# A change to a kernel

A Trainium2 kernel in raw Bass. Each change is traced through the code before it is run; then its result is given, and at the end why.

## The inputs

From the reference program:

~~~python
D_MODEL = 1024
BATCH = 1
SEQ = 256
DEPTH = 1
N_HEADS_A = 8
N_KV_HEADS_A = 2
HEAD_DIM_A = 64
IDX_HEADS = 8
IDX_DIM = 64
TOPK_MAX = 256
Q_BLOCK = 128
CONV_CH = 512
CONV_WIDTH = 31
N_MEM = 256
MEM_HEADS = 4
MEM_HEAD_DIM = 128
N_BRANCHES = 3
N_GROUPS = 4
EXPERTS_PER_GROUP = 8
N_EXPERTS = N_GROUPS * EXPERTS_PER_GROUP
TOP_K_INNER = 2
D_FF_EXPERT = 256
ROPE_THETA = 10000.0
EPS = 1e-6
SPLIT_SIZES = (
    N_HEADS_A * HEAD_DIM_A,
    N_KV_HEADS_A * HEAD_DIM_A,
    N_KV_HEADS_A * HEAD_DIM_A,
    IDX_HEADS * IDX_DIM,
    IDX_DIM,
    IDX_HEADS,
    2 * CONV_CH,
    MEM_HEADS * MEM_HEAD_DIM,
    N_BRANCHES * D_MODEL,
)
IN_COLS = sum(SPLIT_SIZES)
DEPTH_2 = 2
HEAD_DIM = 64
MIX_WIDTH = D_MODEL
ATT_Q_HEADS = (MIX_WIDTH // 2) // HEAD_DIM
ATT_KV_HEADS = 2
ATT_GROUP = ATT_Q_HEADS // ATT_KV_HEADS
ATT_WIDTH = ATT_Q_HEADS * HEAD_DIM
ATT_KV_WIDTH = ATT_KV_HEADS * HEAD_DIM
WINDOW = 128
BLOCK = 128
RWKV_HEADS = (MIX_WIDTH // 4) // HEAD_DIM
N_MOD = 9
def setup_inputs(seed=0):
    out = dict(first_inputs(seed))
    for name, value in second_inputs(seed + 1).items():
        if name != "x":
            out[name + "_2"] = value
    return out
def setup_inputs(seed=0):
    import zlib
    import numpy as np
    out = dict(_drawn_inputs(seed))
    spreads = {}
    factors = {'b_gate': 8.0,
     'ln_b': 4.933,
     'g_mem': 3.443,
     'g_qm': 8.0,
     'g_km': 3.572,
     'b_re': 8.0,
     'att_q_gain_2': 7.604,
     'att_k_gain_2': 7.569,
     'att_sinks_2': 12.271,
     'rwkv_w_w2_2': 8.0,
     'rwkv_a0_2': 3.63,
     'rwkv_a_w2_2': 4.054,
     'rwkv_k_k_2': 2.67,
     'rwkv_gn_w_2': 3.482,
     'rwkv_gn_b_2': 21.868}
    for name, (base, spread) in spreads.items():
        noise = np.random.default_rng([zlib.crc32(name.encode()), seed]).standard_normal(out[name].shape)
        drawn = base * np.exp(spread * noise) if base else spread * noise
        out[name] = __import__('jax').numpy.asarray(drawn.astype(out[name].dtype))
    for name, factor in factors.items():
        out[name] = (out[name] * factor).astype(out[name].dtype)
    return out
~~~

## The kernel

This version passes the check below. Parts that the changes do not touch are left out, as marked.

~~~python
import math
from contextlib import ExitStack
from dataclasses import dataclass
import numpy as np
import concourse.bass as bass
from concourse import mybir
P = 128
D = 1024
KD = D // P
T = 256
NT = T // P
EPS = 1e-6
# ... lines 13 to 28 left out
ADA_COLS = 512
ADA_CHUNKS = 9 * D // ADA_COLS
KB = 256
DECAY_C = math.exp(-0.5)
KK_SHIFT = 24
def _constants():
# ... lines 35 to 66 left out
    parts = dict(eye=eye, ones=ones, small=small, half=half, rot=rot, dup0=dup0, dup1=dup1, cos=cos,
                 sin=sin, causal0=causal0, causal1=causal1, window1=window1, strict=strict, incl=incl,
                 reset=reset, before=(p[:, None] < p[None, :]).astype(np.float32),
                 iota=np.tile(p.astype(np.float32), (P, 1)), **{f"level{n}": v for n, v in enumerate(levels)})
# ... lines 71 to 74 left out
    return np.ascontiguousarray(np.concatenate(list(parts.values()), axis=1)), where
# ... lines 76 to 81 left out
SEMAPHORES = {
# ... lines 83 to 95 left out
    "act_step": "a step of its own chain", "params_more": "parameter columns of block 2, taps and biases", "params": "parameter columns", "c_act": "silu(c)",
    "sq": "four chunks of squares", "rs": "reciprocal norms", "ki_sq": "squares of the index key",
    "qka_sq": "squares of attention queries and key", "qkm_sq": "squares of memory queries and keys",
    "rl_ready": "rectified index logits", "glu_in": "conv value and gate", "att_exp": "exponentials and sums",
    "att_pT": "transposed probabilities", "oa_ready": "sparse attention output", "om_ready": "memory attention output",
    "swa_ready": "window attention output", "ob_ready": "conv branch output", "router_exp": "the router's exponentials",
    "silu_ready": "silu of a gate block", "praw_ready": "RWKV projections", "lora_in": "low-rank inputs",
    "sw_ready": "decay and rate sigmoids", "kk_sq": "squares of the removal key", "att_sq": "squares of q and k",
    "w_ready": "decay products", "sconv_in": "short conv inputs", "m1_ready": "first half of a doubling",
    "r_ready": "a chunk's right-hand side", "yc_sq": "squares of the centred output",
    "kdup_ready": "keys on both partition halves",
    "uhi_ready": "the high part of half of a unit's up weights", "dhi_ready": "that of its down weights",
    "gt_hi": "a step's turned activations, high part (or whole, for a gathered tile)",
    "hg_high": "the high part of a chunk of the gathered h", "y_copied": "half of a group's output, on chip",
# ... lines 110 to 116 stand in the diff
    "rs_used": "the reciprocal norms are used", "ki_normed": "index key, normed", "idx_roped": "index queries and key",
    "qka_normed": "queries and key, normed", "rl_used": "rectified logits are used", "qa_roped": "queries, rotated",
    "ka_roped": "key, rotated", "dsa_mask": "the mask of selected keys", "qkm_normed": "memory queries and keys, normed",
    "conv_y": "convolution output", "att_max": "scaled scores and their maxima", "att_p": "probabilities",
    "yc_ready": "centred output", "yn_ready": "scaled output", "merged": "gated sum of the branches",
    "x_ready": "a chunk of the residual", "x_ready_pe": "the last residual", "router_max": "the groups' maximum",
    "router_top2": "the two best experts' logits", "goh_ready": "each token's group, one-hot",
    "ids_ready": "the groups in the order of work", "perm_ready": "the gathering matrices",
    "cin_ready": "combine weights within a token's group", "cg_ready": "those of the gathered tokens",
    "phi_ready": "the high part of a slab of a split projection", "plo_ready": "and its low part",
    "gut": "a step's hidden activations", "ada_step": "one of eight parts of an adaLN chunk added",
    "ada_ready": "four adaLN columns", "state_ready": "the recurrent state",
    "pm_ready": "token-shifted projections", "kk_raw": "removal key before its norm", "cs_ready": "summed log decays",
    "kk_sum": "its clamped squared norm", "bonus_in": "r k r_k", "rwkv_in": "the recurrence's operands",
    "att_normed": "q and k, normed", "off_ready": "off-diagonal blocks", "solve_ready": "the inverses",
    "u_ready": "a chunk's solution", "y_ready": "the output on chip", "mix_ready": "RWKV output",
    "conv_ready": "short convolution's output",
# ... lines 134 to 140 stand in the diff
    kind: str
    group: int
    x: int
# ... lines 144 to 148 left out
    def split(self):
# ... lines 150 to 203 left out
def build(nc, a, out, dbg=None):
    F = mybir.dt.float32
# ... lines 206 to 211 left out
    with ctx:
        def sb(name, shape):
            return ctx.enter_context(nc.sbuf_tensor(name, shape, F))
        S = {name: ctx.enter_context(nc.semaphore(name)) for name in SEMAPHORES}
# ... lines 216 to 228 left out
        lora_g = sb("lora_g", [P, LAYERS, T])
        c_act = sb("c_act", [P, KD])
        modg = sb("modg", [P, LAYERS * 6, KD])
# ... lines 232 to 237 stand in the diff
        silu_at = nc.sbuf_base
        silu = sb("silu", [P, 2, T])
        gu = sb("gu", [P, 2, T])
# ... lines 241 to 246 left out
        region_at = (nc.sbuf_base + 31) // 32 * 32
        region = sb("region", [P, region_n])
        bank = [ctx.enter_context(nc.psum_tensor(f"bank{i}", [P, 512], F)) for i in range(8)]
        def C(name, lo=0, hi=None):
            at, w = CW[name]
            return const[:, at + lo:at + (w if hi is None else hi)]
# ... lines 253 to 275 left out
        def parts_at(name, shape, offset):
            return nc.alloc_sbuf_tensor_at(name, [P, *shape], FR, offset=offset)
        def over(name, view, shape=(SLAB,)):
            return parts_at(name, shape, region_at + 4 * (view.offset - region[:, 0:1].offset))
        slab_low = [parts_at(f"slab_low{n}", [SLAB], slab_at + 4 * SLAB * n) for n in range(SLOTS)]
        def zone(at, n):
            return region[:, at:at + n]
        def split_zone(name, at, shape):
            return parts_at(name, shape, region_at + 4 * at)
        d_raw = [zone(8 * KB * x, SLAB) for x in range(2)]
        d_low = [split_zone(f"d_low{x}", 8 * KB * x, [SLAB]) for x in range(2)]
        d_hi = [split_zone(f"d_hi{x}", (16 + 8 * x) * KB, [SLAB]) for x in range(2)]
# ... lines 288 to 300 stand in the diff
        ffn_ada = [zone((72 + 4 * x) * KB, 2 * ADA_COLS) for x in range(4)]
        gT_hi = [parts_at(f"gT_hi{b}", [2, T], silu_at + 4096 * b) for b in range(2)]
        gT_lo = [parts_at(f"gT_lo{b}", [2, T], silu_at + 4096 * b + 2048) for b in range(2)]
        gT_few = [nc.alloc_sbuf_tensor_at(f"gT_few{b}", [P, 2, P], F, offset=silu_at + 4096 * b)
# ... lines 305 to 335 left out
        def col(name, j=0, layer=None):
            tile, at, _ = par_at(name, layer)
            return tile[:, at + j:at + j + 1]
# ... lines 339 to 345 left out
        def route(name, t, n):
            at = ROUTE[name][0]
            return rscratch[:, t, at:at + n]
# ... lines 349 to 396 left out
        UNITS, SLOTS_OF = plan()
# ... lines 398 to 408 left out
        def place(s):
# ... lines 410 to 418 left out
        GROUPS = [(t, h) for t in range(NT) for h in (0, 1, 4, 5)]
        MEM_GROUPS = [(t, h) for t in range(NT) for h in (0, 2)]
# ... lines 421 to 426 left out
        def _(pe):
            w = Seen()
            n_slab = [0]
            def mm(o, lhsT, rhs, start=False):
                return nc.tensor.matmul(o, lhsT, rhs, start=start, stop=True, skip_group_check=True)
            def product(consumer):
                n = len(ring)
                if n >= RING:
                    who, k = ring[n - RING]
                    if who:
                        pe.wait_ge(S["read_by_" + who], k)
                b = n % RING
                ring.append((consumer, sum(r == consumer for r, _ in ring) + 1))
                (for_act if consumer == "act" else for_dve).append(b)
                return bank[b]
# ... lines 442 to 454 left out
            def transpose(o, in_, last=None):
                k = in_.shape[0]
                return nc.tensor.transpose(o, in_, C("eye")[0:k, 0:k])
# ... lines 458 to 461 left out
            def projection(rhs, nblocks, consumer, kc=KD, k=16, first=None, per_slab=None):
                per = per_slab or SLAB // (kc * P)
                here = {}
                def block(b):
# ... lines 466 to 469 left out
                    for j in range(kc):
                        if first and b == 0:
                            pe.wait_ge(S[first], w(first))
# ... lines 473 to 483 left out
            def project_split(blocks, w_hi, x_hi, x_lo, paced=False):
                for b in blocks:
                    if b % 2 == 0:
                        hi, lo = split_slab(b // 2, w_hi)
                    if paced and b == 0:
                        places = [product("act")[:, 0:T] for _ in range(2)]
                        for kc in range(KD):
                            pe.wait_ge(S["h_split"], w("h_split"))
# ... lines 492 to 510 left out
            def norm_sum(kc=KD):
                ps = product("act")
                for j in range(kc):
                    if j % 2 == 0:
                        pe.wait_ge(S["sq"], w("sq"))
                    m = mm(ps[:, 0:T], C("ones"), sq[:, j, :], j == 0)
                m.then_inc(S["for_act"], 1)
            def pair_sum(src, mat="half", consumer="act"):
                ps = product(consumer)
                n = src.shape[-1] if len(src.shape) == 2 else 2 * T
                mm(ps[:, 0:n], C(mat), src, True).then_inc(S["for_" + consumer], 1)
# ... lines 522 to 603 left out
            def bank_free(s, seg):
# ... lines 605 to 610 left out
                elif unit.split:
                    pe.wait_ge(S["gt_lo"], low_steps(old))
# ... lines 613 to 616 left out
            def ada_add(s, add, seg):
# ... lines 618 to 621 left out
                for b in range(4):
                    m = mm(o[:, T + b:T + b + 1], acc[:, b * P:(b + 1) * P], C("ones")[:, 0:1], True)
                summed[s] = n + 1
                return m
            def turn_step(s, add):
                o = place(s)
# ... lines 628 to 632 left out
                m.then_inc(S["tr_done"], 1)
            def ffn_sum(s, add, seg):
                if add is not None:
# ... lines 636 to 646 stand in the diff
                    m.then_inc(S["bank_done"], 1)
            def down_split(unit, first, middle=None, last=False):
                b = unit.u % 2
                pe.wait_ge(S["dlo_ready"], split_units(unit.u))
                pe.wait_ge(S["gt_lo"], low_steps(unit.steps[-1]))
                hi = d_hi[d_hi_of(unit)][:, :].rearrange("p (j d) -> p j d", j=2)
                lo = d_low[b][:, :].rearrange("p (j d) -> p j d", j=2)
                for j in range(2):
                    for d in range(KD):
                        o, c = bank[4 + d // 2][:, (d % 2) * T:(d % 2 + 1) * T], slice(d * P, (d + 1) * P)
                        mm(o, hi[:, j, c], gT_hi[b][:, j, :], first and j == 0 and d % 2 == 0)
# ... lines 658 to 680 left out
            def scatter(i):
                pe.wait_ge(S["y_copied"], 2 * i)
                for d in range(KD):
                    m = mm(bank[4 + d // 2][:, (d % 2) * T:(d % 2 + 1) * T], y_few[:, d * P:(d + 1) * P],
# ... lines 685 to 688 left out
            def down(unit, middle=None):
                if unit.split:
# ... lines 691 to 694 left out
            def moe():
                quiet()
                members = [u for u in UNITS if u.seg == 0]
# ... lines 698 to 709 stand in the diff
                        if kc == 3 and s == unit.steps[-1]:
                            m.then_inc(S["half_mid"], 1)
                        if kc == KD - 1:
                            m.then_inc(S["up_done"], 1)
# ... lines 714 to 720 stand in the diff
                down(members[-1])
                scatter(N_GROUP - 1)
                while len(ring) % RING:
                    ring.append((None, 0))
            def ffn(seg):
# ... lines 726 to 729 left out
                for unit, j, s, pending in SLOTS_OF[seg][:-1]:
# ... lines 731 to 733 left out
                    if s == s0:
                        for kc in range(KD):
                            pe.wait_ge(S["h_split"], w("h_split"))
# ... lines 737 to 806 left out
            mm(ps[:, 0:52], C("ones")[0:1, :], brow[0:1, :], True).then_inc(S["for_act"], 1)
# ... lines 808 to 872 left out
            both = [(own, g) for g in range(len(GROUPS))] + [(mem, g) for g in range(len(MEM_GROUPS))]
            for i in range(len(both) + 2):
# ... lines 875 to 885 left out
                if 1 <= i <= len(both):
                    (_, turn, _), g = both[i - 1]
                    turn(g)
                if i >= 2:
                    (_, _, output), g = both[i - 2]
                    output(g)
            pe.wait_ge(S["om_ready"], w("om_ready"))
            project(B1["om"], KD, "dve", kc=4)
# ... lines 894 to 914 stand in the diff
            for n, (mat, t, c) in enumerate((("ones", 0, 0), ("ones", 1, 0), ("before", 0, 1), ("ones", 0, 2),
# ... lines 916 to 922 stand in the diff
                for n, i in enumerate(group):
                    for t in range(NT):
                        m = transpose(ps[:, n * T + t * P:n * T + (t + 1) * P], perm[:, t, i * P:(i + 1) * P])
                m.then_inc(S["for_act"], 1)
            pe.wait_ge(S["cin_ready"], w("cin_ready"))
            ps = product("dve")
            for i in range(N_GROUP - 1):
                for t in range(NT):
                    m = mm(ps[:, i * 8:(i + 1) * 8], perm[:, t, i * P:(i + 1) * P], route("cin", t, 8),
# ... lines 932 to 934 left out
            for l in range(LAYERS):
                for part in range(2):
# ... lines 937 to 1076 left out
                    parts = [V["o"][:, j, :] for j in range(4)] + [V["yr"][:, j, :] for j in range(2)] \
# ... lines 1078 to 1110 left out
        def _(act):
# ... lines 1112 to 1123 left out
            def read(ins):
                ins.then_inc(S["read_by_act"], 1)
# ... lines 1126 to 1129 left out
            def evac(dst, src_cols=None, func=ACT.Copy, shape=None, **kw):
                ps = take()
                src = ps[:, 0:src_cols or T]
                if shape:
                    src = src.rearrange("p (a b) -> p a b", a=shape)
                read(nc.scalar.activation(dst, src, func, **kw))
            def rsqrt_of(ps_ap, dst, scale, bias, sem=None):
# ... lines 1137 to 1142 left out
                act.wait_ge(S["read_by_act"], w.n["read_by_act"])
# ... lines 1144 to 1147 left out
            def squares(src, dst=None):
                for x in range(0, src.shape[1], 2):
                    nc.scalar.activation(sq[:, x:x + 2, :], src[:, x:x + 2, :], ACT.Square)\
                        .then_inc(S["sq"], 1)
            def norm(glu_next=False, parts=None, shift=None):
                tables(LNEXP)
                for x in range(0, KD, 2):
                    act.wait_ge(S["x_ready"], w("x_ready", 2))
                    nc.scalar.activation(sq[:, x:x + 2, :], xT[:, x:x + 2, :], ACT.Square).then_inc(S["sq"], 1)
                rsqrt_of(take()[:, 0:T], rsB[:, 0:T], 1.0 / D, C("small", 0, 1), "rs")
                if glu_next:
                    split_h(shift=shift)
                else:
                    split_h(parts)
                    split_slab(mix_hi, 2)
            def attention(groups, sc, pr, pT, o, mem=False, sink=None):
# ... lines 1164 to 1178 left out
                def turned(g):
# ... lines 1180 to 1182 left out
                    act.wait_ge(S["read_by_act"], w.n["read_by_act"])
# ... lines 1184 to 1196 left out
            def attend(groups, sc, pr, pT, o, sem, **kw):
                exps, turned, output = attention(groups, sc, pr, pT, o, **kw)
# ... lines 1199 to 1204 left out
                act.wait_ge(S["read_by_act"], w.n["read_by_act"])
                act.sem_inc(S[sem], 1)
            def up_high(h):
# ... lines 1208 to 1212 left out
                nc.scalar.activation(w_hi[h % 3][:, :], slab[slot][:, :], ACT.Copy).then_inc(S["uhi_ready"], 1)
            def down_high(unit):
# ... lines 1215 to 1219 left out
                nc.scalar.activation(d_hi[x][:, :], d_raw[b], ACT.Copy).then_inc(S["dhi_ready"], 1)
            low_slabs = iter(low_used)
            def split_slab(w_hi, k):
                slot, there = next(low_slabs)
                act.wait_ge(S[f"slab{slot}_in"], there)
                nc.scalar.activation(w_hi[k % 3][:, :], slab[slot][:, :], ACT.Copy).then_inc(S["phi_ready"], 1)
            def split_h(h_hi=h_hi, shift=None):
                for j in range(KD):
# ... lines 1228 to 1232 left out
                    ins.then_inc(S["h_high"], 1)
            def silu_of(s):
# ... lines 1235 to 1237 left out
                nc.scalar.activation(act_s, place(s)[:, 0:T], ACT.Silu).then_inc(S["silu_ready"], 1)
            def moe():
                tables(SILU)
                members = [u for u in UNITS if u.seg == 0]
                def turned_high(s):
# ... lines 1243 to 1247 left out
                    src = place(s)[:, 0:T].rearrange("p (a b) -> p a b", a=2)
                    dst = gT_hi[b][:, :, t * P:(t + 1) * P] if unit.split else gT_few[b][:, :, :]
                    nc.scalar.activation(dst, src, ACT.Copy).then_inc(S["gt_hi"], 1)
                def copy_y(i):
                    act.wait_ge(S["down_done"], next(u.u for u in members if u.group == i and u.x == 7) + 1)
                    if i > 1:
                        act.wait_ge(S["scattered"], i - 1)
# ... lines 1255 to 1261 stand in the diff
                for unit, t, s, pending in SLOTS_OF[0]:
                    for x in pending:
                        silu_of(x)
                    if unit is None:
                        tables(LNEXP)
                    if unit is not None and t == 0:
                        up_high(unit.halves[0] + 2)
                        if unit is not members[0] and UNITS[unit.u - 1].split:
# ... lines 1270 to 1278 left out
            def ffn(seg, chained):
# ... lines 1280 to 1282 left out
                def hidden_high(s):
# ... lines 1284 to 1287 left out
                    nc.scalar.activation(gT_hi[b][:, j, :], gu_f[s % 2], ACT.Copy).then_inc(S["gt_hi"], 1)
# ... lines 1289 to 1313 left out
            act.wait_ge(S["read_by_act"], w.n["read_by_act"])
# ... lines 1315 to 1318 left out
            act.wait_ge(S["read_by_act"], w.n["read_by_act"])
# ... lines 1320 to 1325 left out
            act.wait_ge(S["read_by_act"], w.n["read_by_act"])
# ... lines 1327 to 1332 left out
            act.wait_ge(S["read_by_act"], w.n["read_by_act"])
            nc.scalar.activation(sq[:, 0, :], B1["ki"], ACT.Square).then_inc(S["ki_sq"], 1)
# ... lines 1335 to 1341 left out
            act.wait_ge(S["read_by_act"], w.n["read_by_act"])
            act.sem_inc(S["params_more"], 1)
            nc.scalar.activation(sq[:, 1:5, :], B1["qa"], ACT.Square)
            nc.scalar.activation(sq[:, 5, :], B1["ka"], ACT.Square).then_inc(S["qka_sq"], 1)
# ... lines 1346 to 1349 left out
            for g, (t, h) in enumerate(GROUPS):
# ... lines 1351 to 1357 left out
                act.wait_ge(S["read_by_act"], w.n["read_by_act"])
# ... lines 1359 to 1364 left out
            act.wait_ge(S["read_by_act"], w.n["read_by_act"])
# ... lines 1366 to 1373 left out
            act.wait_ge(S["read_by_act"], w.n["read_by_act"])
            nc.scalar.activation(sq[:, 0:4, :], B1["qm"], ACT.Square)
            nc.scalar.activation(sq[:, 4:8, :], B1["km"], ACT.Square).then_inc(S["qkm_sq"], 1)
# ... lines 1377 to 1405 left out
            both = [(own, g) for g in range(len(GROUPS))] + [(mem, g) for g in range(len(MEM_GROUPS))]
            for i in range(len(both) + 2):
# ... lines 1408 to 1410 left out
                if 1 <= i <= len(both):
                    (_, turned, _), g = both[i - 1]
                    turned(g)
                if i >= 2:
                    (_, _, output), g = both[i - 2]
                    output(g)
                if i == len(GROUPS) + 1 or i == len(both) + 1:
                    act.wait_ge(S["read_by_act"], w.n["read_by_act"])
                    act.sem_inc(S["oa_ready" if i == len(GROUPS) + 1 else "om_ready"], 1)
            act.wait_ge(S["merged"], 1)
            norm(glu_next=True)
            act.wait_ge(S["router_max"], w("router_max"))
            for t in range(NT):
                m = nc.scalar.activation(route("ge", t, 4), route("lg", t, 4), ACT.Exp, bias=route("ngmax", t, 1),
                                         accum_out=route("gsum", t, 1))
# ... lines 1426 to 1441 stand in the diff
                shift = lambda s, l=l: (lambda j: ada[:, 72 * l + 3 * s * 8 + j:72 * l + 3 * s * 8 + j + 1])
                norm(glu_next=True, shift=shift(0))
# ... lines 1444 to 1447 left out
                norm(parts=m_hi)
                for b in range(8):
                    evac(V["praw"][:, b, 1:1 + T])
                    if b % 2 and b < 6:
                        split_slab(mix_hi, b // 2 + 3)
                act.wait_ge(S["read_by_act"], w.n["read_by_act"])
# ... lines 1454 to 1470 left out
                act.wait_ge(S["read_by_act"], w.n["read_by_act"])
# ... lines 1472 to 1474 left out
                nc.scalar.activation(sq[:, 0:2, :], V["kk"], ACT.Square).then_inc(S["kk_sq"], 1)
                nc.scalar.activation(sq[:, 2:6, :], V["q"], ACT.Square)
                nc.scalar.activation(sq[:, 6, :], V["k"], ACT.Square).then_inc(S["att_sq"], 1)
# ... lines 1478 to 1499 left out
                act.wait_ge(S["read_by_act"], w.n["read_by_act"])
                act.sem_inc(S["kdup_ready"], 1)
                exps, turned, output = attention(GROUPS, V["sc"], V["pr"], V["pT"], V["o"], sink=l)
                for lev in range(6):
                    for g in range(2):
                        evac(V["M1"][:, g, :], 512)
                        act.wait_ge(S["read_by_act"], w.n["read_by_act"])
# ... lines 1507 to 1512 left out
                    if SHORT_FIRST + lev < 6:
                        evac(short[SHORT_FIRST + lev])
                        if SHORT_FIRST + lev == 5:
                            act.wait_ge(S["read_by_act"], w.n["read_by_act"])
                            act.sem_inc(S["sconv_in"], 1)
                for c4 in range(4):
                    evac(V["R"], T)
                    act.wait_ge(S["read_by_act"], w.n["read_by_act"])
# ... lines 1521 to 1527 left out
                act.wait_ge(S["read_by_act"], w.n["read_by_act"])
                act.sem_inc(S["swa_ready"], 1)
                act.wait_ge(S["yc_ready"], w("yc_ready"))
                nc.scalar.activation(sq[:, 0:2, :], V["W"], ACT.Square).then_inc(S["yc_sq"], 1)
                rsqrt_of(take()[:, 0:512], rsB[:, 0:512], 1.0 / 64, C("small", 1, 2), "rs")
                act.wait_ge(S["mix_ready"], l + 1)
                first = next(u for u in UNITS if u.seg == 2 + 2 * l)
# ... lines 1535 to 1541 left out
            act.wait_ge(S["read_by_act"], w.n["read_by_act"])
# ... lines 1543 to 1547 left out
        def _(dve):
# ... lines 1549 to 1557 left out
            def step(ins):
                ins.then_inc(S["dve_step"], 1)
                w("dve_step")
# ... lines 1561 to 1565 left out
            def norm(src, gain, dst, sem="hn", bias=None, split=False, hi=h_hi, lo=h_lo):
                dve.wait_ge(S["rs"], w("rs"))
                for j in range(KD + 3):
                    if j < KD:
                        ins = V_.scalar_tensor_tensor(dst[:, j, :], src[:, j, :], gain(j), rsB[:, 0:T],
                                                      ALU.mult, ALU.mult)
                        if bias is None:
                            ins.then_inc(S[sem], 1)
                        else:
                            step(ins)
                    if bias is not None and 1 <= j <= KD:
                        later(1 if j < KD else 0)
                        V_.tensor_scalar(dst[:, j - 1, :], dst[:, j - 1, :], bias(j - 1), None, ALU.add)\
                            .then_inc(S[sem], 1)
                    if j == KD:
                        dve.wait_ge(S[sem], w(sem, KD))
                        dve.sem_inc(S["rs_used"], 1)
                    if split and j >= 3:
# ... lines 1584 to 1589 stand in the diff
                    if j < KD:
                        V_.scalar_tensor_tensor(hT[:, j, :], xT[:, j, :], gain(j), rsB[:, 0:T], ALU.mult, ALU.mult)\
                            .then_inc(S["hn"], 1)
# ... lines 1593 to 1595 left out
                    if j >= 2:
                        dve.wait_ge(S["h_high"], w("h_high"))
                        V_.scalar_tensor_tensor(h_lo[:, j - 2, :], hT[:, j - 2, :], shift(j - 2),
                                                h_hi[:, j - 2, :].bitcast(F), ALU.add, ALU.subtract)\
                            .then_inc(S["h_split"], 1)
# ... lines 1601 to 1672 left out
            def ada_piece(seg, p):
# ... lines 1674 to 1677 left out
                for k in range(2):
                    kc, part = 2 * q + k, places[r][:, k * ADA_COLS:(k + 1) * ADA_COLS]
# ... lines 1680 to 1695 left out
            def add_output(seg, gate, name, k):
                for x in range(4):
# ... lines 1698 to 1706 left out
                    for d in (2 * x, 2 * x + 1):
                        V_.scalar_tensor_tensor(xT[:, d, :], bank[4 + x][:, (d % 2) * T:(d % 2 + 1) * T], gate(d),
                                                xT[:, d, :], ALU.mult, ALU.add).then_inc(S["x_ready"], 1)
                dve.wait_ge(S["x_ready"], w("x_ready", KD))
            def moe():
                members = [u for u in UNITS if u.seg == 0]
                def hidden(s):
# ... lines 1714 to 1720 left out
                    V_.scalar_tensor_tensor(gu_s, act_s, c, place(s)[:, T:2 * T], ALU.mult, ALU.mult)\
                        .then_inc(S["gut"], 1)
                def turned_low(s):
                    unit = unit_of(s)
                    if not unit.split:
# ... lines 1726 to 1729 left out
                    V_.tensor_tensor(gT_lo[b][:, :, cols], place(s)[:, 0:T].rearrange("p (a b) -> p a b", a=2),
                                     gT_hi[b][:, :, cols].bitcast(F), ALU.subtract).then_inc(S["gt_lo"], 1)
                def copy_y(i):
                    dve.wait_ge(S["down_done"], next(u.u for u in members if u.group == i and u.x == 7) + 1)
                    if i > 1:
# ... lines 1735 to 1743 stand in the diff
                    use, add = ada_slot(0, s)
                    for x in pending:
                        hidden(x)
                    if unit is not None and t == 0:
                        up_low(unit.halves[0] + 2)
                        if unit is not members[0] and UNITS[unit.u - 1].split:
# ... lines 1750 to 1763 left out
            def ffn(seg, gate, chained, mixer=None):
                members = [u for u in UNITS if u.seg == seg]
                s0 = members[0].steps[0]
                def hidden(s):
                    dve.wait_ge(S["silu_ready"], s + 1)
                    if s - 2 >= s0:
                        dve.wait_ge(S["gt_lo"], low_steps(s - 2))
                    V_.tensor_tensor(gu_f[s % 2], act_s, place(s)[:, T:2 * T], ALU.mult).then_inc(S["gut"], 1)
                def hidden_low(s):
# ... lines 1773 to 1775 left out
                    V_.tensor_tensor(gT_lo[b][:, j, :], gu_f[s % 2], gT_hi[b][:, j, :].bitcast(F), ALU.subtract)\
                        .then_inc(S["gt_lo"], 1)
# ... lines 1778 to 1803 left out
            def modulation(l, parts):
                at = 72 * l
                dve.wait_ge(S["ada_ready"], ada_before(1 + 2 * l if 0 in parts else 2 + 2 * l))
# ... lines 1807 to 1905 left out
            both = [(own, g) for g in range(len(GROUPS))] + [(mem, g) for g in range(len(MEM_GROUPS))]
# ... lines 1907 to 1918 left out
            def residual(gate):
                for d in range(KD):
                    ps = take()
                    if gate is None:
                        read(V_.tensor_tensor(xT[:, d, :], xT[:, d, :], ps[:, 0:T], ALU.add))
                    else:
                        read(V_.scalar_tensor_tensor(xT[:, d, :], ps[:, 0:T], gate(d), xT[:, d, :],
                                                     ALU.mult, ALU.add))
# ... lines 1927 to 1937 stand in the diff
            iota44 = b3(iota4, NT)
            ps = take()
            read(V_.tensor_tensor(route2("lg", 36), ps[:, 0:128].rearrange("p (a b) -> p a b", a=2)[:, :, 0:36],
                                  b3(bbc[:, 0:36], NT), ALU.add))
            link(V_.tensor_copy(route2("gpad", 4), route2("lg", 4)))
            for t in range(NT):
                step(V_.max(route("g8", t, 8), route("gpad", t, 16)))
# ... lines 1945 to 1948 left out
            for t in range(NT):
                step(V_.match_replace(route("gpad", t, 16), route("list1", t, 8), route("gpad", t, 16), TAKEN1))
# ... lines 1951 to 1953 left out
            for t in range(NT):
                lg = route("lg", t, 36)[:, 4:36].rearrange("p (g e) -> p g e", g=N_GROUP)
# ... lines 1956 to 1961 stand in the diff
                                  ALU.mult))
            later()
# ... lines 1964 to 1974 left out
            step(V_.tensor_reduce(route2("place", 1), route2("place4", 4), AX, ALU.add))
            link(V_.tensor_reduce(route2("gid", 1), route2("gid4", 4), AX, ALU.add))
            link(V_.tensor_scalar(route2("far", 1), route2("gid", 1), g0, None, ALU.subtract))
            link(V_.tensor_scalar(route2("wrap", 1), route2("far", 1), 0.0, 4.0, ALU.is_lt, ALU.mult))
            link(V_.tensor_tensor(route2("far", 1), route2("far", 1), route2("wrap", 1), ALU.add))
# ... lines 1980 to 1989 stand in the diff
            later()
            for t in range(NT):
                step(V_.max(route("e8", t, 8), route("ein", t, 8)))
# ... lines 1993 to 1997 left out
            for t in range(NT):
                step(V_.match_replace(route("ein", t, 8), route("list1", t, 8), route("ein", t, 8), TAKEN1))
            later()
            for t in range(NT):
                step(V_.match_replace(route("ein", t, 8), route("list2", t, 8), route("ein", t, 8), TAKEN2))
# ... lines 2003 to 2017 left out
            for l in range(LAYERS):
# ... lines 2019 to 2168 left out
                first = next(u for u in UNITS if u.seg == 2 + 2 * l)
# ... lines 2170 to 2177 left out
        def _(sp):
# ... lines 2179 to 2219 left out
            def ada_loads(unit):
                first = next(u for u in UNITS if u.seg == unit.seg)
# ... lines 2222 to 2225 left out
                for r in range(UNITS[unit.u - 1].steps[0] - s0 + 1, unit.steps[0] - s0 + 1):
                    for p in ada_slot(unit.seg, r)[0]:
                        if p == 0 and unit.seg == 0:
                            sp.wait_ge(S["tok_ready"], w("tok_ready"))
# ... lines 2230 to 2266 left out
            def source(unit, which):
# ... lines 2268 to 2270 left out
                part = "w_ffn1" if unit.seg % 2 else "w_ffn2"
# ... lines 2272 to 2283 left out
        def _(pool):
# ... lines 2285 to 2288 left out
            def split_slabs(n, w_hi):
                for k in range(n):
                    slot, _ = next(low_slabs)
                    pool.wait_ge(S["phi_ready"], w("phi_ready"))
                    nc.gpsimd.tensor_tensor(slab_low[slot][:, :], slab[slot][:, :], w_hi[k % 3][:, :].bitcast(F),
                                            ALU.subtract).then_inc(S["plo_ready"], 1)
# ... lines 2295 to 2333 left out
~~~

## The check

Each version is built for the chip and then run in the instruction-level simulator with its race detector on. The run must end, and the outputs must be finite and agree with the reference within bounds. A version can fail by a data race, a semaphore race, a deadlock, NaN or inf, wrong values, a read of memory that it has not written, or a refusal by the build. The simulator fills memory that was never written with NaN and refuses most reads of bytes that still belong to an earlier tile. The race detector takes semaphore waits and drains, with what follows from them, as order. Queue order serves between TensorE's matmuls and transposes, except in the row-tile case below; on another engine it does not order a compute instruction's write after an earlier compute instruction's read, whatever the distance. It also counts as data races, when nothing orders them, two engines on one PSUM bank and 32-partition quadrant, reads included; two matmuls from different row tiles of one tiling mode into one bank and quadrant; and two Pool instructions in which different Q7 cores both read or both write the same 16 partitions, the cores being counted from each operand's start partition. A wait on an engine's compute instruction covers its earlier compute instructions. Most reads of SBUF or PSUM bytes last written under another tensor's name are refused, padding included.

## Change 1, to the kernel above

~~~diff
--- before.py
+++ after.py
@@ -110,7 +110,7 @@
     "tok_ready": "h by tokens",
     "h_high": "the high part of a chunk of the normalised residual",
     "ulo_ready": "the low part of half of a unit's up weights", "dlo_ready": "that of its down weights",
-    "gt_lo": "a step's turned activations, low part", "hg_split": "both parts of a chunk of the gathered h",
+    "gt_lo": "a step's turned activations, low part", "hg_low": "a chunk of the gathered h, low part",
     "h_split": "both parts of a chunk of the normalised residual",
     "dve_step": "a step of its own chains", "hn": "a chunk of the normalised residual",
     "memh": "a chunk of the normalised memory", "memh_all": "all of it, its source is free",
@@ -134,7 +134,7 @@
 }
 SHORT_FIRST, OUT_EARLY = 2, 4
 FFN_UNITS = 11
-GATHER_BANKS = 6
+GATHER_PLACES = 3
 STAGE1_SLABS, MIX_SLABS = 0, 6
 @dataclass
 class Unit:
@@ -232,6 +232,7 @@
         xT = sb("xT", [P, KD, T])
         hT_at = nc.sbuf_base
         hT = sb("hT", [P, KD, T])
+        sq_at = nc.sbuf_base
         sq = sb("sq", [P, KD, T])
         lnt = sb("lnt", [P, 512])
         rsB = sb("rsB", [P, 512])
@@ -288,13 +289,14 @@
         w_hi = [split_zone(f"w_hi{x}", (32 + 8 * x) * KB, [SLAB]) for x in range(3)]
         h_hi, h_lo = split_zone("h_hi", 56 * KB, [KD, T]), split_zone("h_lo", 64 * KB, [KD, T])
         GS = (N_GROUP - 1) * P
-        perm = zone(24 * KB, NT * GS).rearrange("p (t s) -> p t s", t=NT)
+        perm_r = split_zone("perm_r", 24 * KB, [NT, GS])
+        perm = perm_r[:, :, :].bitcast(F)
         elog = zone(27 * KB, NT * N_EXP).rearrange("p (t e) -> p t e", t=NT)
         second = zone(27 * KB + NT * N_EXP, NT * PER_GROUP).rearrange("p (t e) -> p t e", t=NT)
         permT = zone(28 * KB, (N_GROUP - 1) * T).rearrange("p (i t) -> p i t", i=N_GROUP - 1)
         hg_hi, hg_lo = split_zone("hg_hi", 76 * KB, [KD, GS]), split_zone("hg_lo", 88 * KB, [KD, GS])
-        htok = sq[:, :, :].rearrange("p a b -> p (a b)").rearrange("p (t d) -> p t d", t=NT)
-        y_few = htok[:, 1, :]
+        htok_hi, htok_lo = parts_at("htok_hi", [NT, D], sq_at), split_zone("htok_lo", 48 * KB, [NT, D])
+        y_few = sq[:, 4:8, :].rearrange("p a b -> p (a b)")
         moe_acc = [zone((72 + 2 * x) * KB, ADA_COLS) for x in range(2)]
         ffn_acc = [zone((88 + 2 * x) * KB, ADA_COLS) for x in range(2)]
         moe_ada = [hT[:, 4 * x:4 * x + 4, :].rearrange("p a b -> p (a b)") for x in range(2)]
@@ -636,11 +638,13 @@
                     pe.wait_ge(S["gut"], s + 1)
                     ada_add(s, add, seg).then_inc(S["ada_sum"], 1)
             def gather(kc):
-                ps = bank[2 + kc % GATHER_BANKS]
-                if kc >= GATHER_BANKS:
-                    pe.wait_ge(S["hg_split"], kc - GATHER_BANKS + 1)
-                for t in range(NT):
-                    m = mm(ps[:, 0:GS], htok[:, t, kc * P:(kc + 1) * P], perm[:, t, :], t == 0)
+                x = 2 + 2 * (kc % GATHER_PLACES)
+                if kc >= GATHER_PLACES:
+                    pe.wait_ge(S["hg_high"], kc - GATHER_PLACES + 1)
+                    pe.wait_ge(S["hg_low"], kc - GATHER_PLACES + 1)
+                for ps, src in ((bank[x], htok_hi), (bank[x + 1], htok_lo)):
+                    for t in range(NT):
+                        m = mm(ps[:, 0:GS], src[:, t, kc * P:(kc + 1) * P], perm_r[:, t, :], t == 0)
                 m.then_inc(S["for_gather"], 1)
             def bank_signal(m, d):
                 if d % 2 and d < KD - 1:
@@ -698,12 +702,12 @@
                 pe.wait_ge(S["tok_ready"], w("tok_ready"))
                 for kc in range(KD):
                     gather(kc)
-                pe.wait_ge(S["h_split"], w("h_split", KD))
                 for unit, t, s, pending in SLOTS_OF[0][:-1]:
                     if t == 0:
                         slabs_of(unit)
                         if unit.kind == "few" and unit.group == 1 and unit.x == 0:
-                            pe.wait_ge(S["hg_split"], KD)
+                            pe.wait_ge(S["hg_high"], KD)
+                            pe.wait_ge(S["hg_low"], KD)
                     bank_free(s, 0)
                     for kc in range(KD):
                         m = up_mm(unit, t, s, kc)
@@ -714,7 +718,8 @@
                         if kc == 3 and pending:
                             turn_step(s - 1, ada_slot(0, s)[1])
                     if unit is members[0] and t == 0:
-                        pe.wait_ge(S["hg_split"], KD)
+                        pe.wait_ge(S["hg_high"], KD)
+                        pe.wait_ge(S["hg_low"], KD)
                     if s == unit.steps[-1] and unit is not members[0]:
                         last = (lambda: turn_step(s, ada_slot(0, s + 1)[1])) if unit is members[-1] else None
                         down(UNITS[unit.u - 1], last)
@@ -894,21 +899,21 @@
             pe.wait_ge(S["merged"], w("merged"))
             project(B1["merged"], 8, "dve")
             norm_sum()
-            for i in range(KD):
+            ps = product("dve")
+            for kc in range(KD):
                 pe.wait_ge(S["hn"], w("hn"))
-            ps = product("dve")
-            for t in range(NT):
-                for kc in range(KD):
+                for t in range(NT):
                     m = mm(ps[:, t * 64:t * 64 + 36], hT[:, kc, t * P:(t + 1) * P], router[:, kc, :],
                            t == 0 and kc == 0)
             m.then_inc(S["for_dve"], 1)
-            def to_tokens(t):
+            def to_tokens(src, t):
                 for x in range(2):
                     ps = product("act")
                     for j in range(4):
-                        m = transpose(ps[:, j * P:(j + 1) * P], hT[:, 4 * x + j, t * P:(t + 1) * P])
+                        m = transpose(ps[:, j * P:(j + 1) * P], src[:, 4 * x + j, t * P:(t + 1) * P].bitcast(F))
                     m.then_inc(S["for_act"], 1)
-            to_tokens(0)
+            pe.wait_ge(S["h_high"], w("h_high", KD))
+            to_tokens(h_hi, 0)
             pe.wait_ge(S["goh_ready"], w("goh_ready"))
             ps = product("dve")
             goh = [route("goh", t, N_GROUP) for t in range(NT)]
@@ -916,7 +921,10 @@
                                              ("before", 1, 2))):
                 m = mm(ps[:, 4 * c:4 * c + 4], C(mat), goh[t], n == 0)
             m.then_inc(S["for_dve"], 1)
-            to_tokens(1)
+            to_tokens(h_hi, 1)
+            pe.wait_ge(S["h_split"], w("h_split", KD))
+            for t in range(NT):
+                to_tokens(h_lo, t)
             pe.wait_ge(S["perm_ready"], w("perm_ready"))
             for group in ((0, 1), (2,)):
                 ps = product("act")
@@ -1255,7 +1263,7 @@
                     nc.scalar.activation(y_few[:, 0:512], bank[2][:, :], ACT.Copy).then_inc(S["y_copied"], 1)
                 for kc in range(KD):
                     act.wait_ge(S["for_gather"], kc + 1)
-                    nc.scalar.activation(hg_hi[:, kc, :], bank[2 + kc % GATHER_BANKS][:, 0:GS], ACT.Copy)\
+                    nc.scalar.activation(hg_hi[:, kc, :], bank[2 + 2 * (kc % GATHER_PLACES)][:, 0:GS], ACT.Copy)\
                         .then_inc(S["hg_high"], 1)
                     if kc in (3, 7):
                         up_high(kc // 4)
@@ -1426,16 +1434,19 @@
             m.then_inc(S["router_exp"], 1)
             for t in range(NT):
                 for x in range(2):
-                    evac(htok[:, t, x * 512:(x + 1) * 512], 512)
+                    evac(htok_hi[:, t, x * 512:(x + 1) * 512], 512)
             act.wait_ge(S["router_top2"], w("router_top2"))
             for t in range(NT):
                 m = nc.scalar.activation(route("e21", t, 1), route("e8", t, 8)[:, 1:2], ACT.Exp,
                                          bias=route("nv1", t, 1))
             m.then_inc(S["router_exp"], 1)
+            for t in range(NT):
+                for x in range(2):
+                    evac(htok_lo[:, t, x * 512:(x + 1) * 512], 512)
+            act.wait_ge(S["read_by_act"], w.n["read_by_act"])
+            act.sem_inc(S["tok_ready"], 1)
             evac(permT[:, 0:2, :].rearrange("p i t -> p (i t)"), 512)
             evac(permT[:, 2, :])
-            act.wait_ge(S["read_by_act"], w.n["read_by_act"])
-            act.sem_inc(S["tok_ready"], 1)
             moe()
             for l in range(LAYERS):
                 V = B2
@@ -1584,6 +1595,11 @@
                         dve.wait_ge(S["h_high"], w("h_high"))
                         V_.tensor_tensor(lo[:, j - 3, :], hT[:, j - 3, :], hi[:, j - 3, :].bitcast(F),
                                          ALU.subtract).then_inc(S["h_split"], 1)
+            def router_low(first, end):
+                for j in range(first, end):
+                    dve.wait_ge(S["h_high"], w("h_high"))
+                    V_.tensor_tensor(h_lo[:, j, :], hT[:, j, :], h_hi[:, j, :].bitcast(F), ALU.subtract)\
+                        .then_inc(S["h_split"], 1)
             def norm_dense(gain, shift):
                 dve.wait_ge(S["rs"], w("rs"))
                 for j in range(KD + 2):
@@ -1735,9 +1751,9 @@
                         dve.wait_ge(S["scattered"], i - 1)
                     V_.tensor_copy(y_few[:, 512:1024], bank[3][:, :]).then_inc(S["y_copied"], 1)
                 for kc in range(KD):
-                    dve.wait_ge(S["hg_high"], kc + 1)
-                    V_.tensor_tensor(hg_lo[:, kc, :], bank[2 + kc % GATHER_BANKS][:, 0:GS],
-                                     hg_hi[:, kc, :].bitcast(F), ALU.subtract).then_inc(S["hg_split"], 1)
+                    dve.wait_ge(S["for_gather"], kc + 1)
+                    V_.tensor_copy(hg_lo[:, kc, :], bank[3 + 2 * (kc % GATHER_PLACES)][:, 0:GS])\
+                        .then_inc(S["hg_low"], 1)
                     if kc in (3, 7):
                         up_low(kc // 4)
                 for unit, t, s, pending in SLOTS_OF[0]:
@@ -1927,11 +1943,12 @@
                     dve.sem_inc(S["x_ready"], 1)
                 w("x_ready", KD)
             residual(None)
-            norm(xT, lambda j: col("g_ffn", j), hT, split=True)
             for nm, n in (("gpad", 16), ("list1", 8), ("list2", 8)):
                 step(V_.memset(route2(nm, n), PAD))
             step(V_.memset(cpad, PAD))
             link(V_.memset(clist, PAD))
+            norm(xT, lambda j: col("g_ffn", j), hT)
+            router_low(0, 1)
             def wide(v, n):
                 return v.to_broadcast([P, NT, n])
             iota4 = C("iota", 0, N_GROUP)
@@ -1956,6 +1973,7 @@
                 goh = route("goh", t, 4).unsqueeze(2).to_broadcast([P, N_GROUP, PER_GROUP])
                 step(V_.tensor_tensor(elog[:, t, :].rearrange("p (g e) -> p g e", g=N_GROUP), lg, goh, ALU.mult))
             step(V_.tensor_tensor(route2("gid4", 4), route2("goh", 4), iota44, ALU.mult))
+            router_low(1, 5)
             ps = take()
             step(V_.tensor_copy(cpad[:, 0:4], ps[:, 0:4]))
             read(V_.tensor_tensor(route2("place4", 4), ps[:, 4:12].rearrange("p (a b) -> p a b", a=2), route2("goh", 4),
@@ -1980,10 +1998,11 @@
             link(V_.tensor_tensor(route2("dsel", 4), iota44, wide(route2("far", 1), 4), ALU.is_equal))
             for t in range(NT):
                 for i in range(N_GROUP - 1):
-                    step(V_.tensor_scalar(perm[:, t, i * P:(i + 1) * P], C("iota"), route("place", t, 1),
+                    step(V_.tensor_scalar(perm_r[:, t, i * P:(i + 1) * P], C("iota"), route("place", t, 1),
                                           route("dsel", t, 4)[:, i + 1:i + 2], ALU.is_equal, ALU.mult))
             later()
             dve.sem_inc(S["perm_ready"], 1)
+            router_low(5, KD)
             for t in range(NT):
                 step(V_.tensor_reduce(route("ein", t, 8), elog[:, t, :].rearrange("p (g e) -> p e g", g=N_GROUP),
                                       AX, ALU.add))
~~~

### Trace

1. Hunks in order.
   - The semaphore `hg_split` becomes `hg_low`.
   - `GATHER_BANKS` 6 becomes `GATHER_PLACES` 3.
   - `sq_at` is recorded before `sq`.
   - `perm` becomes a float view of `perm_r`; `htok` becomes `htok_hi` (over `sq`) and `htok_lo` (region 48 KB); `y_few` becomes `sq[:, 4:8, :]`.
   - `gather` runs two products per chunk into two banks.
   - The PE in `moe` loses the `h_split` wait and waits on `hg_high` and `hg_low`.
   - The router loop is turned to kc outer, and `to_tokens` runs on `h_hi`, then `h_lo`.
   - ACT reads bank 2+2x, evacuates four more tiles, and raises `tok_ready` before `permT`.
   - DVE gains `router_low`, reads bank 3+2x, moves its memsets before `norm`, and writes `perm_r`.

2. Layout. KB is 256 floats. `perm_r` has 2*384 = 768 floats, so 24 to 27 KB; `elog` starts at 27 KB. `htok_hi` has 2*1024 floats = 8192 bytes, exactly `sq` (8*256 floats). `hT` in front of `sq` is also 8192 bytes, so `sq_at` keeps its alignment. `htok_lo` covers 48 to 56 KB, which is `w_hi[2]` (32+16). `h_hi` starts at 56 KB, so it is clear.

3. Can `w_hi[2]` be overwritten while PE still reads `htok_lo`? In `moe`, ACT calls `up_high(0)` and `up_high(1)` inside the kc loop (32 and 40 KB). The first `% 3 == 2` comes from `up_high(unit.halves[0] + 2)` after the loop. By then ACT has passed `for_gather` >= 8, raised by the last product of chunk 7, which reads `htok_lo`. That wait covers the earlier PE reads.

4. Who used 48 to 56 KB before? The B1 layout is left out. ACT writes `htok_lo` only after `take()` on products PE issued after `project(B1["merged"], ...)` and the `h_split` wait, so earlier PE reads and the DVE work leading to it are ordered. Routing values still needed in the expert phase cannot sit there, since `w_hi[2]` was already written there during it.

5. Names. Gather reads `htok_hi` and `htok_lo` under the names ACT wrote: t 0,1 by x 0,1, 512 columns each, all 2048. `perm` is a bitcast of `perm_r`, so its transposes and the `cin` products keep the name. `y_few` is written under `sq` by ACT (0:512) and DVE (512:1024) before `scatter` reads it. The first copy waits `down_done`, after all gathers, so the `htok_hi` bytes are free. Later squares rewrite `sq` before reading.

6. Does `htok_hi` overwrite squares still read by `norm_sum`? ACT's evacuation waits on a transpose that PE issued after `norm_sum`, and that increment covers the earlier matmuls.

7. Gather banks. kc=0: banks 2,3; kc=1: 4,5; kc=2: 6,7; kc=3: banks 2,3 after `hg_high` >= 1 and `hg_low` >= 1; kc=7: banks 4,5 after both reach 5. ACT reads only even banks, DVE only odd ones, PE writes neither until both counts arrive. The Trainium skill's PSUM page makes two engines on one bank and quadrant an error; here each pair is separated by a wait. Each product opens its own bank with start at t=0, and 384 columns fit 512.

8. The removed DVE wait on `hg_high`: DVE no longer reads `hg_hi` there, only its own bank, ready at `for_gather`. `up_low` still follows as before. PE's uses of the gathered h now wait for both counters at 8, in both places. After the first step a wait to 8 on both precedes the later steps and the downs; the first step passes `bank_free` as in the old code.

9. The removed `h_split` wait in `moe`: it stands earlier, before `to_tokens(h_lo, t)`, with the same count 8. The new `h_high` wait uses PE's own counter, so it asks for 8. Could an earlier norm have raised `h_high`, making 8 too low? `STAGE1_SLABS` is 0 and the printed split norms are this one and block 2's. DVE's own first per-chunk waits also start from its counter; the stage-1 lines are left out. No printed line shows an earlier raise.

10. `router_low` trips: (0,1), (1,5), (5,8): 1+4+3 = 8 waits on `h_high` and 8 increments, each index once. `hT` was made visible to DVE by `norm`'s own wait on `hn` at j==KD. `h_hi` is ordered by `h_high`.

11. Router loop: start is set only at t=0, kc=0. The t=1 columns 64:100 then find clear bits and overwrite, as the skill's PSUM page says of a matmul without `first_mm`. Each of the eight `hn` waits precedes both uses of its chunk.

12. Deadlock? PE: router, `h_high`, two transposes groups, `goh_ready`, counts, two groups, `h_split` 8, four groups, `perm_ready`, permT, `cin_ready`. DVE: router take, `goh_ready`, `router_low(1,5)`, counts take, `perm_ready`, `router_low(5,8)`, top two. ACT: four evacuations, `router_top2`, exp, four evacuations, `tok_ready`, two permT. DVE reaches `h_split` 8 and `router_top2` needing from PE only counts that it issued earlier, and from ACT `h_high`, which ACT raises before it waits `router_max`. PE's possible bank waits for the low parts need only reads of earlier products, and ACT makes its own of these before it waits `router_top2`. No cycle. The take orders match: hi 4, lo 4, permT 2.

13. `tok_ready` earlier: SP then loads `moe_ada` into `hT`. DVE's last `hT` read raises `h_split`; PE waits it, transposes, and ACT waits the result before `tok_ready`. PE's router reads are earlier in that chain, and so are ACT's `h_hi` copies. No reader of `hT` remains.

14. `permT` is now written after `tok_ready`. `scatter` waits `y_copied` >= 2*i, and ACT's increment comes after the permT evacuations. Do the permT banks collide with gather? `moe` calls `quiet()` before any gather; its body is left out. The old `tok_ready` covered ACT's permT reads but not DVE's `cin` read, so `quiet()` already has to cover ring reads by at least DVE; whether it covers ACT is not printed.

15. Moved memsets: they follow `residual`, whose takes follow the merged projection, itself after `om_ready` and `merged`. Older ACT and PE readers are thereby done. The steps still precede `link` on `gpad`.

16. Operands: both gather operands are FR, as in the other split products; transposes bitcast to F; DVE and ACT writing FR from PSUM occurs already. The values are one-hot sums of already rounded parts, so the gathered high and low parts should lose nothing.

17. Weighing: no certain fault on the printed lines. The riskiest access is `htok_lo` on `w_hi[2]`, closed by `act.wait_ge(S["for_gather"], kc + 1)` at kc=7. What remains is the unseen `quiet()` against ACT's late permT reads, a possible bank race. The forecast is a pass.

Verdict before the run: it passes the check (chance of passing: 79 in 100).

### Result

The version passed the check. It also gave the right result on a Trainium2 chip.

## Why change 1 passed

A near version read memory that it had not written, or went out of bounds:

~~~text
RuntimeError: Attempt to read data for sbuf tensor region (id: 36) accessed memory that's potentially conflicting with
  - perm_r_64 (line 278, 
~~~

From that version to this one:

~~~diff
--- before.py
+++ after.py
@@ -111,5 +111,5 @@
     "h_high": "the high part of a chunk of the normalised residual",
     "ulo_ready": "the low part of half of a unit's up weights", "dlo_ready": "that of its down weights",
-    "gt_lo": "a step's turned activations, low part", "hg_low": "both parts of a chunk of the gathered h",
+    "gt_lo": "a step's turned activations, low part", "hg_low": "a chunk of the gathered h, low part",
     "h_split": "both parts of a chunk of the normalised residual",
     "dve_step": "a step of its own chains", "hn": "a chunk of the normalised residual",
@@ -290,6 +290,6 @@
         h_hi, h_lo = split_zone("h_hi", 56 * KB, [KD, T]), split_zone("h_lo", 64 * KB, [KD, T])
         GS = (N_GROUP - 1) * P
-        perm = zone(24 * KB, NT * GS).rearrange("p (t s) -> p t s", t=NT)
         perm_r = split_zone("perm_r", 24 * KB, [NT, GS])
+        perm = perm_r[:, :, :].bitcast(F)
         elog = zone(27 * KB, NT * N_EXP).rearrange("p (t e) -> p t e", t=NT)
         second = zone(27 * KB + NT * N_EXP, NT * PER_GROUP).rearrange("p (t e) -> p t e", t=NT)
~~~

The easiest place to break is the selection matrix at 24 KB of `region`, because it is now written under one name and used through two views. DVE writes it with `step(V_.tensor_scalar(perm_r[:, t, i * P:(i + 1) * P], ...`, and `gather` reads `perm_r`. The transposes into `permT` and the `cin` products still read `perm`. The line that keeps this right is `perm = perm_r[:, :, :].bitcast(F)`: the float view belongs to the tensor that was written.

In the near version `perm` was `zone(24 * KB, NT * GS)`, a slice of `region`, over the same bytes. Its run was refused: a read of "sbuf tensor region (id: 36)" conflicts with "perm_r_64". The message does not name the reading instruction; likely it is a transpose or `cin` product on `perm`. The other differing line only changes the text describing `hg_low`.

The deciding rule is the one stated with the check and shown by the message: most reads of bytes last written under another tensor's name are refused. It is not a skill-page rule. Both views name the same 768 floats, 24 to 27 KB, so the message does not show that the near version would give wrong values on a chip; that is not run.

The gather banks hold too: a pair is rewritten only after both `hg_high` and `hg_low` reach `kc - GATHER_PLACES + 1`.

The trace in hindsight. Step 5 decided it: "`perm` is a bitcast of `perm_r`, so its transposes and the `cin` products keep the name", which is where the near version broke. Step 17 ranked `htok_lo` as riskier, though step 3 had closed that with the `for_gather` wait. Step 14 left `quiet()` against ACT's late `permT` reads open; the simulator pass shows no race there in the checker. Steps 4, 8, 9, 14 and 15 rested partly on left-out lines: the B1 layout, `bank_free`, the stage-1 lines, `quiet()` and the readers before the moved memsets.

To carry over. When a change moves a buffer's writes to a new tensor name over the same bytes, check that every remaining reader, including views kept for another dtype, is derived from the new name by a bitcast and not from the old enclosing tensor.
